# A change to a kernel

A Trainium2 kernel in Tile for eight cores. Each change is traced through the code before it is run; then its result is given, and at the end why.

## The inputs

From the reference program:

~~~python
D_MODEL = 1024
BATCH = 1
SEQ = 1024
DEPTH = 1
CHUNK = 64
HEAD_DIM = 64
SB_HEADS = 8
SB_WIDTH = SB_HEADS * HEAD_DIM
SW_Q_HEADS = 8
SW_KV_HEADS = 2
SW_GROUP = SW_Q_HEADS // SW_KV_HEADS
SW_WIDTH = SW_Q_HEADS * HEAD_DIM
SW_KV_WIDTH = SW_KV_HEADS * HEAD_DIM
WINDOW = 128
WINDOW_CHUNKS = WINDOW // CHUNK
Q_BLOCK = 128
N_BRANCH = 2
IN_WIDTH = 3 * SB_WIDTH + SW_WIDTH + 2 * SW_KV_WIDTH + N_BRANCH * D_MODEL
IN_SPLITS = (SB_WIDTH, 2 * SB_WIDTH, 3 * SB_WIDTH,
             3 * SB_WIDTH + SW_WIDTH,
             3 * SB_WIDTH + SW_WIDTH + SW_KV_WIDTH,
             3 * SB_WIDTH + SW_WIDTH + 2 * SW_KV_WIDTH,
             3 * SB_WIDTH + SW_WIDTH + 2 * SW_KV_WIDTH + D_MODEL)
PEER_HEADS = 8
PEER_NKEYS = 128
PEER_EXPERTS = PEER_NKEYS * PEER_NKEYS
PEER_QDIM = 256
PEER_HALF = PEER_QDIM // 2
PEER_TOPK = 16
PEER_BLOCK = 128
RMS_EPS = 1e-6
kernel_name = 'hybrid_sb_swa_peer_adaln_block'
_drawn_inputs = setup_float32
def setup_float32(seed: int = 0) -> dict:
    key = jax.random.key(0)
    ks = jax.random.split(key, 16)
    f32 = jnp.float32
    d = D_MODEL
    return {
        'x': jax.random.normal(ks[0], (BATCH, SEQ, d), f32),
        'c': jax.random.normal(ks[1], (BATCH, d), f32),
        'w_ada': jax.random.normal(ks[2], (DEPTH, d, 6 * d), f32) * d ** -0.5,
        'b_ada': jax.random.normal(ks[3], (DEPTH, 6 * d), f32) * 0.01,
        'norm1_g': 1.0 + 0.02 * jax.random.normal(ks[4], (DEPTH, d), f32),
        'w_in': jax.random.normal(ks[5], (DEPTH, d, IN_WIDTH), f32) * d ** -0.5,
        'sb_proj': jax.random.normal(ks[6], (DEPTH, SB_WIDTH, d), f32) * SB_WIDTH ** -0.5,
        'sw_proj': jax.random.normal(ks[7], (DEPTH, SW_WIDTH, d), f32) * SW_WIDTH ** -0.5,
        'sw_sinks': jax.random.normal(ks[8], (DEPTH, SW_Q_HEADS), f32),
        'w_out': jax.random.normal(ks[9], (DEPTH, d, d), f32) * d ** -0.5,
        'norm2_g': 1.0 + 0.02 * jax.random.normal(ks[10], (DEPTH, d), f32),
        'peer_wq': jax.random.normal(ks[11], (DEPTH, d, PEER_HEADS * PEER_QDIM), f32) * d ** -0.5,
        'peer_sub_keys': jax.random.normal(ks[12], (DEPTH, PEER_HEADS, 2, PEER_NKEYS, PEER_HALF), f32) * PEER_HALF ** -0.5,
        'peer_u': jax.random.normal(ks[13], (DEPTH, PEER_EXPERTS, d), f32) * d ** -0.5,
        'peer_v': jax.random.normal(ks[14], (DEPTH, PEER_EXPERTS, d), f32) * PEER_HEADS ** -0.5,
        'final_g': 1.0 + 0.02 * jax.random.normal(ks[15], (d,), f32),
    }
def setup_float32(seed=0):
    import zlib
    import numpy as np
    out = dict(_drawn_inputs(seed))
    spreads = {}
    factors = {'b_ada': 3.125,
     'norm1_g': 3.929,
     'sw_sinks': 187.392,
     'norm2_g': 10.487,
     'final_g': 22.541}
    for name, (base, spread) in spreads.items():
        noise = np.random.default_rng([zlib.crc32(name.encode()), seed]).standard_normal(out[name].shape)
        drawn = base * np.exp(spread * noise) if base else spread * noise
        out[name] = jnp.asarray(drawn.astype(out[name].dtype))
    for name, factor in factors.items():
        out[name] = (out[name] * factor).astype(out[name].dtype)
    return out
def setup_inputs():
    return {k: jnp.asarray(v).astype(jnp.bfloat16) for k, v in setup_float32(0).items()}
~~~

## The kernel

This version passes the check below. Parts that the changes do not touch are left out, as marked.

~~~python
from concourse import mybir
import concourse.bass as bass
BF = mybir.dt.bfloat16
H = mybir.dt.float16
F = mybir.dt.float32
FR = mybir.dt.float32r
I32 = mybir.dt.int32
A = mybir.ActivationFunctionType
O = mybir.AluOpType
X = mybir.AxisListType.X
GROUPS = [list(range(8))]
NEG = -1.0e6
KB = 1024
# ... lines 14 to 25 left out
def body(tc, ins, outs, P, PS, dbg=None, stop=None):
# ... lines 27 to 29 left out
    def T(shape, dt, kb, name):
        uid[0] += 1
        return P.tile(shape, dt, name=f"{name}_{uid[0]}", tag=f"{name}_{uid[0]}", offset=int(kb * KB))
    def PA(name, dt=F):
        return PS.tile([128, 1024], dt, name=name, tag="A", bufs=2)
    def PB(name, dt=F):
        return PS.tile([128, 512 if dt == F else 1024], dt, name=name, tag="B", bufs=2)
    def P1(name, tag, dt=F):
        return PS.tile([128, 512 if dt == F else 1024], dt, name=name, tag=tag, bufs=1)
    def exchange(out, in_, **kw):
        with tc.collective(replica_groups=GROUPS, shared_outs=[out], sems=1) as cc:
            (r,) = cc.sems
            inc = cc.remote_dma_broadcast_einops(out, in_, remote_sem=r, **kw)
            cc.wait_inc(r, inc, acquire=[out])
    ident = T([128, 128], BF, 168, "ident")
    identh = T([128, 128], H, 168.25, "identh")
    identf = T([128, 128], F, 168.5, "identf")
    sbmask = T([128, 128], BF, 169, "sbmask")
    swbias = T([128, 256], BF, 169.25, "swbias")
    iota_b = T([128, 128], BF, 169.75, "iota_b")
    modT = T([128, 8, 6], F, 170, "modT")
    smallv = T([128, 128], F, 170.25, "smallv")
    fg_b = T([128, 1024], BF, 170.75, "fg_b")
    g1_b = T([128, 1024], F, 172.75, "g1_b")
    E16 = T([16, 2, 8, 128], FR, 176.75, "E16")
    x1 = T([128, 1024], F, 184.75, "x1")
    xown = T([128, 1024], BF, 188.75, "xown")
# ... lines 57 to 61 left out
    cvec = T([128, 8], BF, 166, "cvec")
    bada = T([1, 768], BF, 0, "bada")
    gb16 = T([8, 2, 128], BF, 1.5, "gb16")
    sink1 = T([128, 1], BF, 167.75, "sink1")
    wada = T([128, 8, 768], BF, 96, "wada")
    xb = T([128, 8, 1024], BF, 80, "xb")
    wb = T([128, 8, 640], BF, 128, "wb")
    wf = T([128, 8, 640], H, 138, "wf")
# ... lines 70 to 88 left out
    nhalf, phalf = smallv[:, 112:120], smallv[:, 120:128]
# ... lines 90 to 92 left out
    g.affine_select(identf[:], onesf[:], pattern=[[-1, 128]], compare_op=O.is_equal, fill=0.0, base=0, channel_multiplier=1)
    v.tensor_copy(ident[:], identf[:])
    v.tensor_copy(identh[:], identf[:])
    g.memset(zc[:], 0.0)
    g.affine_select(mf[:], zc[:], pattern=[[-1, 128]], compare_op=O.is_gt, fill=NEG, base=0, channel_multiplier=1)
    v.tensor_copy(sbmask[:], mf[:])
    g.iota(iot[:], pattern=[[1, 128]], base=0, channel_multiplier=0, allow_small_or_imprecise_dtypes=True)
    v.tensor_copy(iota_b[:], iot[:])
    for w in range(2):
        v.tensor_copy(E16[:, w, :, :], identf[0:16, 8 * w:8 * w + 8].unsqueeze(2).to_broadcast([16, 8, 128]))
    for h in range(8):
        g.memset(slopes[:, h:h + 1], -8.0 * 2.0 ** (-(h + 1)))
    nc.sync.dma_start(out=slope[:], in_=slopes[:, bass.ds(pid, 1)])
    g.iota(nidx[:], pattern=[[1, 128]], base=0, channel_multiplier=0)
    off = 0
    for a in range(8):
        n = 16 // (a + 1)
        g.iota(payl[:, off:off + n], pattern=[[1, n]], base=16 * a, channel_multiplier=0)
        off += n
    g.iota(payl[:, 42:50], pattern=[[16, 8]], base=128, channel_multiplier=0)
    with tc.high_priority(offset=-300):
        g.iota(d0[:], pattern=[[-1, 256]], base=128, channel_multiplier=1, allow_small_or_imprecise_dtypes=True)
        v.tensor_scalar(d1[:], d0[:], -1.0, None, op0=O.mult)
        v.tensor_tensor(d0[:], d0[:], d1[:], O.max)
        v.tensor_scalar(d0[:], d0[:], slope[:, 0:1], None, op0=O.mult)
        v.memset(d0[0:64, 0:64], NEG)
        v.memset(d0[0:64, 192:256], NEG)
        v.memset(d0[64:128, 0:128], NEG)
        v.tensor_copy(swbias[:], d0[:])
    csf = T([128, 8], F, 166.25, "csf")
    csh = T([128, 8], H, 166.5, "csh")
    one1 = T([1, 1], H, 166.75, "one1")
    mymod = T([128, 6], F, 167, "mymod")
    s.activation(csf[:], cvec[:], A.Silu)
    v.tensor_copy(csh[:], csf[:])
    v.memset(one1[:], 1.0)
    ps_m = PB("ps_m")
    for j in range(6):
        for k in range(8):
            pe.matmul(ps_m[:, j:j + 1], wada[:, k, j * 128:(j + 1) * 128], csh[:, k:k + 1], start=(k == 0), stop=False)
        pe.matmul(ps_m[:, j:j + 1], bada[0:1, j * 128:(j + 1) * 128], one1[:], start=False, stop=True)
    v.tensor_copy(mymod[:], ps_m[:, 0:6])
    exchange(modT[:], mymod[:], repeat="R p j -> S p R j")
    mod = modT[:].rearrange("p r j -> p (r j)")
    wi = ins["w_in"][0].rearrange("(k p) n -> p k n", p=128)
    v.tensor_copy(wb[0:1, 0, 0:1], mymod[0:1, 0:1])
    for c0, n, src in ((0, 64, pid * 64 + 1536), (64, 64, pid * 64), (128, 64, kvh * 64 + 2048), (192, 64, pid * 64 + 512),
                       (256, 64, pid * 64 + 1024), (320, 64, kvh * 64 + 2176), (384, 128, pid * 128 + 2304), (512, 128, pid * 128 + 3328)):
        nc.sync.dma_start(out=wb[:, :, c0:c0 + n], in_=wi[:, :, bass.ds(src, n)])
    urs = []
    uv = ins["peer_u"][0].rearrange("(a p) d -> p a d", p=128)
    for q in range(4):
        ur = T([128, 4, 1024], BF, (64, 72, 96, 104)[q], "ur")
        nc.sync.dma_start(out=ur[:], in_=uv[:, 4 * q:4 * q + 4, :])
        urs.append(ur)
    nc.sync.dma_start(out=xown[:], in_=ins["x"][0, bass.ds(pid * 128, 128), :])
    nc.sync.dma_start(out=fg_b[:], in_=ins["final_g"][:].unsqueeze(0).to_broadcast([128, 1024]))
    ps_g = PB("ps_g", BF)
    for i in range(2):
        pe.transpose(ps_g[:, i * 8:i * 8 + 8], gb16[0:8, i, :], ident[0:8, 0:8])
    v.tensor_copy(gvec[:].rearrange("p a k -> p (a k)"), ps_g[:, 0:16])
    a1, a2 = smallv[:, 32:40], smallv[:, 40:48]
    v.scalar_tensor_tensor(a1, mod[:, 8:16], 1.0, gvec[:, 0, :], O.add, O.mult)
    v.scalar_tensor_tensor(a2, mod[:, 32:40], 1.0, gvec[:, 1, :], O.add, O.mult)
    xT = T([128, 8, 1024], BF, 112, "xT")
    jk = T([128, 1024], BF, 8, "jk")
    jk2 = T([128, 1024], BF, 10, "jk2")
    ssc = smallv[:, 0:8]
    cs16 = smallv[:, 8:24]
    rstd_c, std_c = smallv[:, 8:16], smallv[:, 16:24]
    for a in range(8):
        if a % 4 == 3:
            v.scalar_tensor_tensor(jk2[:], xb[:, a, :], 1.0, xb[:, a, :], O.mult, O.mult, accum_out=ssc[:, a:a + 1])
        else:
            s.activation(jk[:], xb[:, a, :], A.Square, accum_out=ssc[:, a:a + 1])
    for a in range(8):
        pt = P1("pt", "CD"[a % 2], BF)
        for k in range(8):
            pe.transpose(pt[:, k * 128:(k + 1) * 128], xb[:, a, k * 128:(k + 1) * 128], ident[:])
        (s.copy if a == 7 else v.tensor_copy)(xT[:, :, a * 128:(a + 1) * 128], pt[:].rearrange("p (k t) -> p k t", k=8))
# ... lines 173 to 179 stand in the diff
        pe.matmul(ps_b1[0:2, 0:256], sh[:, k, :], wb[:, k, 0:256], start=(k == 0), stop=(k == 7))
# ... lines 181 to 188 stand in the diff
    pe.transpose(ps_t[0:16, 0:128], cs16, identf[:])
    row16 = T([16, 128], FR, 3, "row16")
    v.tensor_copy(row16[:], ps_t[0:16, 0:128])
    rstd_b = T([128, 1024], F, 80, "rstd_b")
    std_r = T([2, 1024], FR, 84, "std_r")
    for n in range(2):
        ps_r, ps_s = P1("ps_r", "C"), P1("ps_s", "D")
        for b in range(4):
            bs = slice(b * 128, (b + 1) * 128)
            pe.matmul(ps_r[:, bs], E16[:, 0, 4 * n + b, :], row16[:], start=True, stop=True)
            pe.matmul(ps_s[:, bs], E16[:, 1, 4 * n + b, :], row16[:], start=True, stop=True)
        s.copy(rstd_b[:, n * 512:(n + 1) * 512], ps_r[:])
        v.tensor_copy(std_r[:, n * 512:(n + 1) * 512], ps_s[0:2, :])
    ps_t2 = PB("ps_t2")
    pe.transpose(ps_t2[0:8, 0:128], mod[:, 16:24], identf[:])
    row8 = T([16, 128], FR, 167.5, "row8")
    row8f = T([16, 128], F, 3.5, "row8f")
    v.memset(row8f[:], 0.0)
    v.tensor_copy(row8f[0:8, :], ps_t2[0:8, 0:128])
    v.tensor_copy(row8[:], row8f[:])
    for n in range(2):
        ps_g1 = PB("ps_g1")
        for a in range(4):
# ... lines 212 to 328 stand in the diff
        if i % 2 == 0:
# ... lines 330 to 335 stand in the diff
        nc.sync.dma_start(out=projs[i][:], in_=ins[n][0].rearrange("(q p) n -> p q n", p=128))
# ... lines 337 to 343 stand in the diff
    for q in range(4):
        nc.sync.dma_start(out=wqs[q // 2][:, :, (q % 2) * 512:(q % 2 + 1) * 512], in_=wqv[:, :, q * 512:(q + 1) * 512])
    keyT = T([128, 16, 128], FR, 148, "keyT")
    for q in range(2):
        pk = P1("pk", "C", BF)
# ... lines 349 to 398 stand in the diff
        return
    qf = T([128, 16, 128], FR, 4, "qf")
    sc = T([128, 16, 128], F, 12, "sc")
    sci = sc[:].bitcast(I32)
    sc2 = T([128, 16, 128], F, 20, "sc2")
    tv = T([128, 8, 2, 16], F, 28, "tv")
    tvf = tv[:].rearrange("p h q a -> p (h q) a")
    for q in range(4):
        pq = PB("pq")
        for i in range(4):
            hp = q * 4 + i
            for k in range(8):
                pe.matmul(pq[:, i * 128:(i + 1) * 128], wqs[hp // 8][:, k, (hp % 8) * 128:(hp % 8 + 1) * 128], h2h[:, k, :], start=(k == 0), stop=(k == 7))
        s.copy(qf[:, q * 4:q * 4 + 4, :].rearrange("p a b -> p (a b)"), pq[:])
        psc = PB("psc")
        for i in range(4):
            hp = q * 4 + i
            pe.matmul(psc[:, i * 128:(i + 1) * 128], qf[:, hp, :], keyT[:, hp, :], start=True, stop=True)
        v.scalar_tensor_tensor(
            sci[:, q * 4:q * 4 + 4, :], psc[:].bitcast(I32).rearrange("p (a b) -> p a b", a=4), -128,
            nidx[:].unsqueeze(1).to_broadcast([128, 4, 128]), O.bitwise_and, O.bitwise_or)
        for hp in range(q * 4, q * 4 + 4):
            v.max(tvf[:, hp, 0:8], sc[:, hp, :])
            v.match_replace(sc2[:, hp, :], tvf[:, hp, 0:8], sc[:, hp, :], -1e30)
            v.max(tvf[:, hp, 8:16], sc2[:, hp, :])
    ii = T([128, 256], I32, 29, "ii")
    idxf = T([128, 8, 2, 16], F, 30, "idxf")
    v.tensor_single_scalar(ii[:], tv[:].bitcast(I32).rearrange("p h q a -> p (h q a)"), 127, O.bitwise_and)
    v.tensor_copy(idxf[:].rearrange("p h q a -> p (h q a)"), ii[:])
    cand = T([128, 8, 50], F, 4, "cand")
    cand2 = T([128, 8, 50], F, 5.75, "cand2")
    off = 0
    for a in range(8):
        n = 16 // (a + 1)
        v.tensor_tensor(cand[:, :, off:off + n], tv[:, :, 0, a:a + 1].to_broadcast([128, 8, n]), tv[:, :, 1, 0:n], O.add)
        off += n
    v.tensor_tensor(cand[:, :, 42:50], tv[:, :, 0, 8:16], tv[:, :, 1, 0:1].to_broadcast([128, 8, 8]), O.add)
    candi = cand[:].bitcast(I32)
    v.scalar_tensor_tensor(candi, candi, -256, payl[:].unsqueeze(1).to_broadcast([128, 8, 50]), O.bitwise_and, O.bitwise_or)
    bv = T([128, 8, 16], F, 7.5, "bv")
    for h in range(8):
        v.max(bv[:, h, 0:8], cand[:, h, :])
        v.match_replace(cand2[:, h, :], bv[:, h, 0:8], cand[:, h, :], -1e30)
        v.max(bv[:, h, 8:16], cand2[:, h, :])
    ex = T([128, 8, 16], F, 8, "ex")
    gd = smallv[:, 96:104]
    v.tensor_tensor(ex[:], bv[:], bv[:, :, 0:1].to_broadcast([128, 8, 16]), O.subtract)
    s.activation(ex[:], ex[:], A.Exp)
    v.tensor_reduce(gd, ex[:], X, O.add)
    v.reciprocal(gd, gd)
    ijg = T([128, 3, 128], F, 10.5, "ijg")
    v.tensor_tensor(ijg[:, 2, :].rearrange("p (h k) -> p h k", h=8), ex[:], gd.unsqueeze(2).to_broadcast([128, 8, 16]), O.mult)
    bi = T([128, 2, 128], I32, 8.5, "bi")
    rk = T([128, 2, 128], F, 9.5, "rk")
    bvi = bv[:].bitcast(I32).rearrange("p h k -> p (h k)")
    v.tensor_single_scalar(bi[:, 0, :], bvi, 0xF0, O.bitwise_and)
    v.tensor_single_scalar(bi[:, 1, :], bvi, 0x0F, O.bitwise_and)
    v.tensor_copy(rk[:], bi[:])
    sel = T([128, 16, 128], BF, 12, "sel")
    for w in range(2):
        rv = rk[:, w, :].rearrange("p (h k) -> p h k", h=8)
        for a in range(16):
            v.scalar_tensor_tensor(
                sel[:, a, :].rearrange("p (h k) -> p h k", h=8), rv, float(16 * a if w == 0 else a),
                idxf[:, :, w, a:a + 1].to_broadcast([128, 8, 16]), O.is_equal, O.mult)
        v.tensor_tensor(sel[:, 0:8, :], sel[:, 0:8, :], sel[:, 8:16, :], O.add)
        v.tensor_tensor(sel[:, 0:4, :], sel[:, 0:4, :], sel[:, 4:8, :], O.add)
        v.tensor_tensor(sel[:, 0:2, :], sel[:, 0:2, :], sel[:, 2:4, :], O.add)
        v.tensor_tensor(ijg[:, w, :], sel[:, 0, :], sel[:, 1, :], O.add)
    ijgT = T([128, 3, 128], F, 166, "ijgT")
    pij = PB("pij")
    for w in range(3):
        pe.transpose(pij[:, w * 128:(w + 1) * 128], ijg[:, w, :], identf[:])
    v.tensor_copy(ijgT[:].rearrange("p a b -> p (a b)"), pij[:, 0:384])
    Vs = [T([128, 8, 1024], BF, 64, "V"), T([128, 8, 1024], BF, 96, "V")]
    vv = ins["peer_v"][0].rearrange("(a p) d -> p a d", p=128)
    for q in range(4):
        nc.sync.dma_start(out=Vs[q // 2][:, (q % 2) * 4:(q % 2) * 4 + 4, :], in_=vv[:, q * 4:q * 4 + 4, :])
    gS = [T([128, 16, 512], H, 112, "gS"), T([128, 16, 512], H, 80, "gS")]
    grecv = [T([128, 8, 16, 64], H, 144, "grecv"), T([128, 8, 16, 64], H, 128, "grecv")]
    for hf in range(2):
        gsend = T([128, 8, 16, 64], H, 16 * hf, "gsend")
        gsv = gsend[:].rearrange("p s i t -> p (s i) t")
        for tg in range(16):
            oa = T([128, 4, 128], H, 160 + 1 * (tg % 3), "oa")
            ob = T([128, 4, 128], H, 163 + 1 * (tg % 3), "ob")
            for u in range(4):
                t = hf * 64 + tg * 4 + u
                v.tensor_scalar(oa[:, u, :], iota_b[:], ijgT[:, 0, t:t + 1], ijgT[:, 2, t:t + 1], op0=O.is_equal, op1=O.mult)
                (g if u % 2 else v).tensor_scalar(ob[:, u, :], iota_b[:], ijgT[:, 1, t:t + 1], None, op0=O.is_equal)
            pg = PB("pg1")
            for u in range(4):
                pe.matmul(pg[:, u * 128:(u + 1) * 128], ob[:, u, :], oa[:, u, :], start=True, stop=True)
            dst = gsv[:, :, tg * 4:tg * 4 + 4].rearrange("p n t -> p t n")
            s.copy(dst, pg[:].rearrange("p (t n) -> p t n", t=4))
        if hf == 0:
            exchange(grecv[0][:], gsend[:], rearrange="R p S i t -> S p R i t")
    for hf in range(2):
        for e in range(0, 16, 2):
            pS = PA("pS")
            for b in range(2):
                o = pS[:, b * 512:(b + 1) * 512].rearrange("p (r t) -> p r t", r=8)
                for k in range(8):
                    pe.matmul(o, UT[:, e + b, k, :], every[:, :, k, hf * 64:hf * 64 + 64], start=(k == 0), stop=(k == 7))
            s.activation(gS[hf][:, e:e + 2, :].rearrange("p e t -> p (e t)"), pS[:], A.Gelu)
    exchange(grecv[1][:], gsend[:], rearrange="R p S i t -> S p R i t")
    ov = outs[0][0].rearrange("(r h t) d -> h t r d", r=8, h=2)
    def weigh(hf):
        for e in range(16):
            w = gS[hf][:, e, :].rearrange("p (r t) -> p r t", r=8)
            v.tensor_tensor(w, w, grecv[hf][:, :, e, :], O.mult)
    x2s = [T([128, 1024], F, 160, "x2")] * 2
    ofs = [T([128, 1024], BF, 164, "of")] * 2
    xgs = [T([128, 1024], F, 32, "xg")] * 2
    s3 = smallv[:, 104:112]
    oalls = [T([128, 8, 1024], BF, 40, "oall")] * 2
    def produce(hf, gq):
        ysend = T([128, 8, 2, 64], H, 8 * hf + 2 * gq, "ysend")
        yr = T([128, 8, 2, 64], H, 16 + 8 * hf + 2 * gq, "yr")
        for b in range(2):
            dt = 2 * gq + b
            pV = P1("pV", "CD"[b])
            for e in range(16):
                pe.matmul(pV[:], Vs[e // 8][:, e % 8, dt * 128:(dt + 1) * 128], gS[hf][:, e, :], start=(e == 0), stop=(e == 15))
            dst = ysend[:, :, b, :]
            src = pV[:].rearrange("p (r t) -> p r t", r=8)
            if b == 0:
                v.tensor_scalar(dst, src, mod[:, 40 + dt:41 + dt], None, op0=O.mult)
            else:
                s.activation(dst, src, A.Copy, scale=mod[:, 40 + dt:41 + dt])
        exchange(yr[:], ysend[:], rearrange="R p S k t -> S p R k t")
        return yr
    def consume(hf, gq, yr):
        hs = slice(hf * 64, hf * 64 + 64)
        cs = slice(gq * 256, (gq + 1) * 256)
        x2, of, xg, oall = x2s[hf], ofs[hf], xgs[hf], oalls[hf]
        for w in (4, 2, 1):
            v.tensor_tensor(yr[:, 0:w], yr[:, 0:w], yr[:, w:2 * w], O.add)
        po = PB("po", H)
        for b in range(2):
            pe.transpose(po[hs, b * 128:(b + 1) * 128], yr[:, 0, b, :], identh[:])
        v.tensor_tensor(x2[hs, cs], po[hs, 0:256], x1[hs, cs], O.add)
        s.activation(of[hs, cs], x2[hs, cs], A.Square, scale=1.0 / 32.0, accum_out=s3[hs, gq:gq + 1])
        v.tensor_tensor(xg[hs, cs], x2[hs, cs], fg_b[hs, cs], O.mult)
        if gq == 3:
            v.tensor_reduce(s3[hs, 4:5], s3[hs, 0:4], X, O.add)
            v.tensor_scalar(s3[hs, 4:5], s3[hs, 4:5], 1e-6, None, op0=O.add)
            g.tensor_tensor(s3[hs, 4:5], s3[hs, 4:5], smallv[hs, 112:113], O.pow)
            v.tensor_scalar(of[hs, 0:640], xg[hs, 0:640], s3[hs, 4:5], None, op0=O.mult)
            s.activation(of[hs, 640:1024], xg[hs, 640:1024], A.Copy, scale=s3[hs, 4:5])
# ... lines 549 to 556 stand in the diff
                yr = produce(hf, gq)
                if held is not None:
                    consume(*held)
                else:
                    weigh(1)
                held = (hf, gq, yr)
        consume(*held)
~~~

## The check

Each version is built for the chip and then run in the instruction-level simulator with its race detector on. The run must end, and the outputs must be finite and agree with the reference within bounds. A version can fail by a data race, a semaphore race, a deadlock, NaN or inf, wrong values, a read of memory that it has not written, or a refusal by the build. The simulator fills memory that was never written with NaN and refuses most reads of bytes that still belong to an earlier tile. Tile gives a tile its slot at its first write; tiles of one tag take their slots in the order in which the code first writes them, while other ready work may be reordered; a deadlock over slots is found when the kernel is built.

## Change 1, to the kernel above

~~~diff
--- before.py
+++ after.py
@@ -173,7 +173,7 @@
     sh = T([128, 8, 2], BF, 167.25, "sh")
     v.tensor_copy(sh[:, :, 0], mod[:, 0:8])
     v.tensor_tensor(sh[:, :, 1], mod[:, 0:8], sh[:, :, 0], O.subtract)
-    bias2 = T([2, 640], FR, 88, "bias2")
+    bias2 = T([2, 384], FR, 88, "bias2")
     ps_b1, ps_b2 = PB("ps_b1"), PB("ps_b2")
     for k in range(8):
         v.tensor_scalar(wf[:, k, 0:256], wb[:, k, 0:256], a1[:, k:k + 1], None, op0=O.mult)
@@ -181,8 +181,14 @@
     v.tensor_copy(bias2[:, 0:256], ps_b1[0:2, 0:256])
     for k in range(8):
         v.tensor_scalar(wf[:, k, 256:640], wb[:, k, 256:640], a1[:, k:k + 1], None, op0=O.mult)
-        pe.matmul(ps_b2[0:2, 0:384], sh[:, k, :], wb[:, k, 256:640], start=(k == 0), stop=(k == 7))
-    v.tensor_copy(bias2[:, 256:640], ps_b2[0:2, 0:384])
+        pe.matmul(ps_b2[0:2, 0:128], sh[:, k, :], wb[:, k, 256:384], start=(k == 0), stop=(k == 7))
+    v.tensor_copy(bias2[:, 256:384], ps_b2[0:2, 0:128])
+    gbias = smallv[:, 24:26]
+    ps_b3 = PB("ps_b3")
+    for j in range(2):
+        for k in range(8):
+            pe.matmul(ps_b3[:, j:j + 1], wb[:, k, 384 + 128 * j:512 + 128 * j], sh[:, k, 0:1], start=(k == 0), stop=(k == 7))
+    v.tensor_scalar(gbias, ps_b3[:, 0:2], 0.5, None, op0=O.mult)
     v.tensor_scalar(cs16.rearrange("p (a b) -> p a b", a=2), ssc.unsqueeze(1).to_broadcast([128, 2, 8]), 1.0 / 1024.0, 1e-6, op0=O.mult, op1=O.add)
     g.tensor_tensor(cs16, cs16, smallv[:, 112:128], O.pow)
     ps_t = PB("ps_t")
@@ -212,117 +218,131 @@
             pe.matmul(ps_g1[:, a * 128:(a + 1) * 128], E16[:, 0, 4 * n + a, :], row8[:], start=True, stop=True)
         s.mul(g1_b[:, n * 512:(n + 1) * 512], ps_g1[:], 0.5)
     qT = T([128, 1024], FR, 148, "qT")
-    kT = T([128, 1024], FR, 152, "kT")
+    kT = [T([128, 1024], FR, 184.75, "kT"), T([128, 1024], FR, 152, "kT")]
+    v.memset(kT[0][64:128, :].bitcast(F), 0.0)
+    v.memset(kT[1][0:64, :].bitcast(F), 0.0)
     for n in (1, 0):
         pp = PA("pp")
-        for i, dst in ((1, kT), (0, qT)):
+        for i in (1, 0):
             o = pp[:, i * 512:(i + 1) * 512]
             for k in range(8):
                 pe.matmul(o, wf[:, k, i * 128:(i + 1) * 128], xT[:, k, n * 512:(n + 1) * 512], start=(k == 0), stop=False)
             pe.matmul(o, bias2[:, i * 128:(i + 1) * 128], std_r[:, n * 512:(n + 1) * 512], start=False, stop=True)
-            v.tensor_tensor(dst[:, n * 512:(n + 1) * 512], o, rstd_b[:, n * 512:(n + 1) * 512], O.mult)
+            ns = slice(n * 512, (n + 1) * 512)
+            if i == 0:
+                v.tensor_tensor(qT[:, ns], o, rstd_b[:, ns], O.mult)
+            else:
+                for b, ks in ((1, slice(64, 128)), (0, slice(0, 64))):
+                    v.tensor_tensor(kT[b][ks, ns], o[ks], rstd_b[ks, ns], O.mult)
     def zmm(j):
         z = PA("z")
         W = 128 * (j + 1)
         for n in range((W + 511) // 512):
             c0, c1 = n * 512, min(W, n * 512 + 512)
-            pe.matmul(z[:, c0:c1], qT[64:128, j * 128:(j + 1) * 128], kT[64:128, c0:c1], start=True, stop=True, skip_group_check=True)
+            pe.matmul(z[:, c0:c1], qT[:, j * 128:(j + 1) * 128], kT[1][:, c0:c1], start=True, stop=True, skip_group_check=True)
             if c1 == W:
                 pe.matmul(z[:, W - 128:W], ident[:], sbmask[:], start=False, stop=True, skip_group_check=True)
         return z, W
-    Ls = {}
-    loff = 8 * KB
-    for j in range(7, -1, -1):
-        z, W = zmm(j)
-        L = T([128, W], F, loff / KB, "L")
-        loff += W * 4
-        s.activation(L[:], z[:, 0:W], A.Softplus, scale=0.125)
-        v.tensor_tensor_scan(L[:, ::-1], L[:, ::-1], L[:, ::-1], 0.0, O.add, O.max)
-        Ls[j] = L
     sinkc = smallv[:, 48:49]
     v.tensor_copy(sinkc, sink1[:])
     mx, nm, den, es = smallv[:, 56:64], smallv[:, 64:72], smallv[:, 72:80], smallv[:, 80:88]
     pw = T([128, 8, 256], H, 0, "pw")
-    for hf in range(2):
-        scw = PA("scw")
-        sv = scw[:].rearrange("p (a n) -> p a n", n=256)
-        for b in range(4):
-            a = hf * 4 + b
-            qb = qT[0:64, a * 128:(a + 1) * 128]
-            if a == 0:
-                pe.matmul(sv[:, b, 0:128], qb, kT[0:64, 0:128], start=True, stop=True, skip_group_check=True)
-                pe.matmul(sv[:, b, 128:256], qb, kT[0:64, 0:128], start=False, stop=True, skip_group_check=True)
-            else:
-                pe.matmul(sv[:, b, :], qb, kT[0:64, (a - 1) * 128:(a + 1) * 128], start=(b % 2 == 0), stop=True, skip_group_check=True)
-            pe.matmul(sv[:, b, :], ident[:], swbias[:], start=False, stop=True, skip_group_check=True)
-        if hf == 0:
-            v.memset(sv[:, 0, 0:128], 8 * NEG)
-        hs = slice(hf * 4, hf * 4 + 4)
-        v.tensor_reduce(mx[:, hs], sv[:, :, :], X, O.max)
-        v.tensor_scalar(mx[:, hs], mx[:, hs], 0.125, sinkc, op0=O.mult, op1=O.max)
-        v.tensor_scalar(nm[:, hs], mx[:, hs], -1.0, None, op0=O.mult)
-        for b in range(4):
-            a = hf * 4 + b
-            s.activation(pw[:, a, :], sv[:, b, :], A.Exp, bias=nm[:, a:a + 1], scale=0.125, accum_out=den[:, a:a + 1])
-    s.activation(es, nm, A.Exp, bias=sinkc, scale=1.0)
-    v.tensor_tensor(den, den, es, O.add)
-    v.reciprocal(den, den)
-    for a in range(8):
-        v.tensor_scalar(pw[:, a, :], pw[:, a, :], den[:, a:a + 1], None, op0=O.mult)
+    pT = T([128, 8, 256], H, 4, "pT")
     vt = T([128, 8, 128], H, 156, "vt")
-    for a in range(8):
+    gs = T([128, 8, 2, 128], H, 158, "gs")
+    gr = T([128, 8, 2, 128], H, 162, "gr")
+    yT = T([128, 1024], H, 92, "yT")
+    ybuf = T([128, 8, 128], H, 94, "ybuf")
+    UT = T([128, 16, 8, 128], BF, 32, "UT")
+    Ls, zs, ats, scs = {}, {}, {}, {}
+    def first(j):
+        off = 8 * KB + 512 * sum(range(j + 2, 9))
+        z, W = zmm(j)
+        Ls[j] = T([128, W], F, off / KB, "L")
+        s.activation(Ls[j][:], z[:, 0:W], A.Softplus, scale=0.125)
+    def scan(j):
+        L = Ls[j]
+        v.tensor_tensor_scan(L[:, ::-1], L[:, ::-1], L[:, ::-1], 0.0, O.add, O.max)
+    def second(j):
+        zs[j] = zmm(j)
+    def weights(j):
+        z, W = zs[j]
+        L = Ls[j]
+        v.scalar_tensor_tensor(L[:], z[:, 0:W], 0.125, L[:], O.mult, O.subtract)
+        ats[j] = T([128, 1024], H, 26.5 + 2 * (j % 2), "at")
+        s.activation(ats[j][:, 0:W], L[:], A.Exp)
+    def values(a):
         pv = PB("pv")
         for k in range(8):
             pe.matmul(pv[:, 0:128], xT[:, k, a * 128:(a + 1) * 128], wf[:, k, 256:384], start=(k == 0), stop=False)
         pe.matmul(pv[:, 0:128], std_r[:, a * 128:(a + 1) * 128], bias2[:, 256:384], start=False, stop=True)
         s.activation(vt[:, a, :], pv[:, 0:128], A.Copy, scale=rstd_c[:, a:a + 1])
-    yT = T([128, 1024], H, 92, "yT")
-    ybuf = T([128, 8, 128], H, 94, "ybuf")
-    pT = T([128, 8, 256], H, 4, "pT")
-    for hf in (1, 0):
+    def window(q):
+        scw = P1("scw", "CD"[q % 2])
+        sv = scw[:].rearrange("p (a n) -> p a n", n=256)
+        scs[q] = sv
+        for b in range(2):
+            a = 2 * q + b
+            qb = qT[:, a * 128:(a + 1) * 128]
+            if a == 0:
+                pe.matmul(sv[:, b, 0:128], qb, kT[0][:, 0:128], start=True, stop=True, skip_group_check=True)
+                pe.matmul(sv[:, b, 128:256], qb, kT[0][:, 0:128], start=False, stop=True, skip_group_check=True)
+            else:
+                pe.matmul(sv[:, b, :], qb, kT[0][:, (a - 1) * 128:(a + 1) * 128], start=(b == 0), stop=True, skip_group_check=True)
+            pe.matmul(sv[:, b, :], ident[:], swbias[:], start=False, stop=True, skip_group_check=True)
+    def wmax(q):
+        sv = scs[q]
+        if q == 0:
+            v.memset(sv[:, 0, 0:128], 8 * NEG)
+        hs = slice(2 * q, 2 * q + 2)
+        v.tensor_reduce(mx[:, hs], sv[:, :, :], X, O.max)
+        v.tensor_scalar(mx[:, hs], mx[:, hs], 0.125, sinkc, op0=O.mult, op1=O.max)
+        v.tensor_scalar(nm[:, hs], mx[:, hs], -1.0, None, op0=O.mult)
+    def wexp(q):
+        for b in range(2):
+            a = 2 * q + b
+            s.activation(pw[:, a, :], scs[q][:, b, :], A.Exp, bias=nm[:, a:a + 1], scale=0.125, accum_out=den[:, a:a + 1])
+    def wnorm(hf):
+        hs = slice(hf * 4, hf * 4 + 4)
+        s.activation(es[:, hs], nm[:, hs], A.Exp, bias=sinkc, scale=1.0)
+        v.tensor_tensor(den[:, hs], den[:, hs], es[:, hs], O.add)
+        v.reciprocal(den[:, hs], den[:, hs])
+        for a in range(hf * 4, hf * 4 + 4):
+            v.tensor_scalar(pw[:, a, :], pw[:, a, :], den[:, a:a + 1], None, op0=O.mult)
+    def wturn(hf):
         pt2 = PB("pt2", H)
         for b in range(8):
             pe.transpose(pt2[:, b * 128:(b + 1) * 128], pw[:, hf * 4 + b // 2, (b % 2) * 128:(b % 2 + 1) * 128], identh[:])
         v.tensor_copy(pT[:, hf * 4:hf * 4 + 4, :].rearrange("p a n -> p (a n)"), pt2[:])
-    for j in range(7, -1, -1):
-        z, W = zmm(j)
-        L = Ls[j]
-        v.scalar_tensor_tensor(L[:], z[:, 0:W], 0.125, L[:], O.mult, O.subtract)
-        at = T([128, 1024], H, 26.5 + 2 * (j % 2), "at")
-        s.activation(at[:, 0:W], L[:], A.Exp)
+    def turn(j):
+        W = 128 * (j + 1)
         pt = PB("pt", H)
         for i in range(j + 1):
-            pe.transpose(pt[:, i * 128:(i + 1) * 128], at[:, i * 128:(i + 1) * 128], identh[:])
+            pe.transpose(pt[:, i * 128:(i + 1) * 128], ats[j][:, i * 128:(i + 1) * 128], identh[:])
         atT = T([128, 1024], H, 144 + 2 * (j % 2), "atT")
         (s.copy if j % 2 else v.tensor_copy)(atT[:, 0:W], pt[:, 0:W])
-        if j % 4 == 3:
-            py = P1("py", "D")
-            for a in range(j, j - 4, -1):
-                o = py[64:128, (a % 4) * 128:(a % 4 + 1) * 128]
-                if a > 0:
-                    pe.matmul(o, vt[:, a - 1, 64:128], pT[:, a, 0:128], start=True, stop=False)
-                pe.matmul(o, vt[:, a, 64:128], pT[:, a, 128:256], start=(a == 0), stop=True)
+        return atT
+    def outs_sb(j, atT, py):
         for i in range(j + 1):
             pe.matmul(py[0:64, (j % 4) * 128:(j % 4 + 1) * 128], vt[:, i, 0:64], atT[:, i * 128:(i + 1) * 128], start=(i == 0), stop=(i == j))
-        if j % 4 == 0:
-            s.copy(yT[:, j * 128:(j + 4) * 128], py[:])
-    gs = T([128, 8, 2, 128], H, 158, "gs")
-    gr = T([128, 8, 2, 128], H, 162, "gr")
-    for n in range(2):
-        for j in range(2):
-            pv = P1("pvg", "C")
-            cs = slice(384 + 128 * j, 512 + 128 * j)
-            ts = slice(n * 512, (n + 1) * 512)
-            for k in range(8):
-                pe.matmul(pv[:], wf[:, k, cs], xT[:, k, ts], start=(k == 0), stop=False)
-            pe.matmul(pv[:], bias2[:, cs], std_r[:, ts], start=False, stop=True)
-            gt = T([128, 512], F, 184.75 + 2 * j, "gt")
-            v.tensor_tensor(gt[:], pv[:], rstd_b[:, ts], O.mult)
-            s.activation(gs[:, 4 * n:4 * n + 4, j, :], gt[:].rearrange("p (a t) -> p a t", a=4), A.Tanh, scale=0.5)
-    exchange(gr[:], gs[:], rearrange="R p S j t -> S p R j t")
-    UT = T([128, 16, 8, 128], BF, 32, "UT")
-    for i in range(16):
-        pu = P1("pu", "C", BF)
+    def outs_sw(hf, py):
+        for a in range(hf * 4, hf * 4 + 4):
+            o = py[64:128, (a % 4) * 128:(a % 4 + 1) * 128]
+            if a > 0:
+                pe.matmul(o, vt[:, a - 1, 64:128], pT[:, a, 0:128], start=True, stop=False)
+            pe.matmul(o, vt[:, a, 64:128], pT[:, a, 128:256], start=(a == 0), stop=True)
+    def gates(i):
+        n, j = i // 2, i % 2
+        pv = PB("pvg")
+        cs = slice(384 + 128 * j, 512 + 128 * j)
+        ts = slice(n * 512, (n + 1) * 512)
+        for k in range(8):
+            pe.matmul(pv[:], wf[:, k, cs], xT[:, k, ts], start=(k == 0), stop=(k == 7))
+        gt = T([128, 512], H, 136 + j, "gt")
+        v.tensor_tensor(gt[:], pv[:], rstd_b[:, ts], O.mult)
+        s.activation(gs[:, 4 * n:4 * n + 4, j, :], gt[:].rearrange("p (a t) -> p a t", a=4), A.Tanh, bias=gbias[:, j:j + 1], scale=0.5)
+    def uturn(i, tag="C"):
+        pu = P1("pu", tag, BF)
         for k in range(8):
             pe.transpose(pu[:, k * 128:(k + 1) * 128], urs[i // 4][:, i % 4, k * 128:(k + 1) * 128], ident[:])
         dst = UT[:, i, :, :].rearrange("p k e -> p (k e)")
@@ -330,6 +350,85 @@
             v.tensor_copy(dst, pu[:])
         else:
             s.copy(dst, pu[:])
+    E = mybir.EngineType
+    ordered = dict(engines={E.PE, E.DVE, E.Activation, E.Pool})
+    with tc.manual_schedule(**ordered):
+        first(7)
+        first(6)
+        scan(7)
+        values(7)
+        first(5)
+        scan(6)
+        values(6)
+        first(4)
+        scan(5)
+        values(5)
+        window(3)
+        first(3)
+        scan(4)
+        window(2)
+        values(4)
+        first(2)
+        wmax(3)
+        wmax(2)
+        values(3)
+        first(1)
+        scan(3)
+        values(2)
+        first(0)
+        scan(2)
+        second(7)
+        values(1)
+        scan(1)
+        second(6)
+        values(0)
+        weights(7)
+        wexp(3)
+        wexp(2)
+        scan(0)
+        window(1)
+        window(0)
+        gates(0)
+        weights(6)
+        wmax(1)
+        wmax(0)
+        wnorm(1)
+        for j in range(7, -1, -1):
+            if j % 4 == 3:
+                py = P1("py", "D") if j == 3 else None
+            if j == 6:
+                wturn(1)
+            if j == 5:
+                wturn(0)
+                py = P1("py", "D")
+                outs_sb(7, held[7], py)
+                outs_sb(6, held[6], py)
+                outs_sw(1, py)
+            if j == 7:
+                held = {}
+            if j > 1:
+                second(j - 2)
+            held[j] = turn(j)
+            if j == 7:
+                wexp(1)
+                wexp(0)
+                wnorm(0)
+            if j > 1:
+                weights(j - 2)
+            if 5 <= j:
+                gates(8 - j)
+            elif j > 0:
+                uturn(4 - j)
+            if j < 6:
+                outs_sb(j, held[j], py)
+            if j == 3:
+                outs_sw(0, py)
+            if j % 4 == 0:
+                s.copy(yT[:, j * 128:(j + 4) * 128], py[:])
+        exchange(gr[:], gs[:], rearrange="R p S j t -> S p R j t")
+        exchange(ybuf[:], yT[:].rearrange("p (a t) -> p a t", t=128), rearrange="R p S t -> S p R t")
+        for i in range(4, 9):
+            uturn(i, "CD"[i % 2])
     projs = [T([128, 4, 1024], BF, 128, "projs"), T([128, 4, 1024], BF, 176.75, "projs")]
     wo = T([128, 8, 1024], BF, 112, "wo")
     for i, n in enumerate(("sb_proj", "sw_proj")):
@@ -337,7 +436,6 @@
     nc.sync.dma_start(out=wo[:], in_=ins["w_out"][0].rearrange("(k p) n -> p k n", p=128))
     kraw = T([128, 16, 128], BF, 144, "kraw")
     nc.sync.dma_start(out=kraw[:], in_=ins["peer_sub_keys"][0].rearrange("h q n c -> n (h q) c"))
-    exchange(ybuf[:], yT[:].rearrange("p (a t) -> p a t", t=128), rearrange="R p S t -> S p R t")
     wqs = [T([128, 8, 1024], BF, 64, "wq"), T([128, 8, 1024], BF, 96, "wq")]
     wqv = ins["peer_wq"][0].rearrange("(k p) n -> p k n", p=128)
     v.tensor_copy(wqs[0][0:1, 0, 0:1], ybuf[0:1, 0, 0:1])
@@ -349,50 +447,55 @@
         for i in range(8):
             pe.transpose(pk[:, i * 128:(i + 1) * 128], kraw[:, q * 8 + i, :], ident[:])
         s.copy(keyT[:, q * 8:q * 8 + 8, :].rearrange("p a b -> p (a b)"), pk[:])
-    ys = T([128, 2, 4, 128], H, 84, "ys")
-    for i in range(2):
-        yv = ybuf[64 * i:64 * i + 64].rearrange("p (q b) t -> p b q t", b=2)
-        v.tensor_copy(ys[0:64, i], yv[:, 0])
-        s.copy(ys[64:128, i], yv[:, 1])
-    m1 = T([128, 8, 128], F, 8, "m1")
-    m2 = T([128, 8, 128], F, 12, "m2")
-    mT = T([128, 8, 128], H, 16, "mT")
-    psm = [PA("psA"), PA("psB")]
-    for n in range(2):
-        r4 = slice(n * 4, n * 4 + 4)
-        for i, mm in ((0, m1), (1, m2)):
-            for r in range(4 * n, 4 * n + 4):
-                for q in range(4):
-                    pe.matmul(psm[i][:, r * 128:(r + 1) * 128], projs[i][:, q, r * 128:(r + 1) * 128], ys[:, i, q, :], start=(q == 0), stop=(q == 3))
-            v.scalar_tensor_tensor(mm[:, r4, :], gr[:, r4, i, :], 1.0, psm[i][:, n * 512:(n + 1) * 512].rearrange("p (r t) -> p r t", r=4), O.add, O.mult)
-        v.tensor_tensor(mT[:, r4, :], m1[:, r4, :], m2[:, r4, :], O.add)
-    ss2 = smallv[:, 88:92]
-    xn2 = T([128, 1024], H, 18, "xn2")
-    for n in range(2):
-        cs = slice(n * 512, (n + 1) * 512)
-        pso = PB("pso")
-        for k in range(8):
-            pe.matmul(pso[:], mT[:, k, :], wo[:, k, cs], start=(k == 0), stop=(k == 7))
-        v.tensor_tensor(x1[:, cs], pso[:], g1_b[:, cs], O.mult)
-        v.tensor_tensor(x1[:, cs], x1[:, cs], xown[:, cs], O.add)
-        s.activation(xn2[:, cs], x1[:, cs], A.Square, scale=1.0 / 32.0, accum_out=ss2[:, n:n + 1])
-    h2h = T([128, 8, 128], H, 156, "h2h")
-    v.scalar_tensor_tensor(ss2[:, 2:3], ss2[:, 0:1], 1e-6, ss2[:, 1:2], O.add, O.add)
-    g.tensor_tensor(ss2[:, 2:3], ss2[:, 2:3], smallv[:, 112:113], O.pow)
-    for n in range(2):
-        cs = slice(n * 512, (n + 1) * 512)
-        v.tensor_scalar(xn2[:, cs], x1[:, cs], ss2[:, 2:3], None, op0=O.mult)
-        ph = PB("ph", H)
-        for k in range(4):
-            kk = n * 4 + k
-            pe.transpose(ph[:, k * 128:(k + 1) * 128], xn2[:, kk * 128:(kk + 1) * 128], identh[:])
-            src = ph[:, k * 128:(k + 1) * 128]
-            if k % 2 == 0:
-                v.tensor_scalar(h2h[:, kk, :], src, a2[:, kk:kk + 1], mod[:, 24 + kk:25 + kk], op0=O.mult, op1=O.add)
-            else:
-                s.activation(h2h[:, kk, :], src, A.Identity, bias=mod[:, 24 + kk:25 + kk], scale=a2[:, kk:kk + 1])
+    with tc.manual_schedule(**ordered):
+        ys = T([128, 2, 4, 128], H, 84, "ys")
+        for i in range(2):
+            yv = ybuf[64 * i:64 * i + 64].rearrange("p (q b) t -> p b q t", b=2)
+            v.tensor_copy(ys[0:64, i], yv[:, 0])
+            s.copy(ys[64:128, i], yv[:, 1])
+        m1 = T([128, 8, 128], F, 8, "m1")
+        m2 = T([128, 8, 128], F, 12, "m2")
+        mT = T([128, 8, 128], H, 16, "mT")
+        psm = [PA("psA"), PA("psB")]
+        for n in range(2):
+            r4 = slice(n * 4, n * 4 + 4)
+            for i, mm in ((0, m1), (1, m2)):
+                for r in range(4 * n, 4 * n + 4):
+                    for q in range(4):
+                        pe.matmul(psm[i][:, r * 128:(r + 1) * 128], projs[i][:, q, r * 128:(r + 1) * 128], ys[:, i, q, :], start=(q == 0), stop=(q == 3))
+                v.scalar_tensor_tensor(mm[:, r4, :], gr[:, r4, i, :], 1.0, psm[i][:, n * 512:(n + 1) * 512].rearrange("p (r t) -> p r t", r=4), O.add, O.mult)
+            v.tensor_tensor(mT[:, r4, :], m1[:, r4, :], m2[:, r4, :], O.add)
+        ss2 = smallv[:, 88:92]
+        xn2 = T([128, 1024], H, 18, "xn2")
+        for n in range(2):
+            cs = slice(n * 512, (n + 1) * 512)
+            pso = PB("pso")
+            for k in range(8):
+                pe.matmul(pso[:], mT[:, k, :], wo[:, k, cs], start=(k == 0), stop=(k == 7))
+            v.tensor_tensor(x1[:, cs], pso[:], g1_b[:, cs], O.mult)
+            v.tensor_tensor(x1[:, cs], x1[:, cs], xown[:, cs], O.add)
+            s.activation(xn2[:, cs], x1[:, cs], A.Square, scale=1.0 / 32.0, accum_out=ss2[:, n:n + 1])
+        for i in range(9, 13):
+            uturn(i, "CD"[i % 2])
+        h2h = T([128, 8, 128], H, 156, "h2h")
+        v.scalar_tensor_tensor(ss2[:, 2:3], ss2[:, 0:1], 1e-6, ss2[:, 1:2], O.add, O.add)
+        g.tensor_tensor(ss2[:, 2:3], ss2[:, 2:3], smallv[:, 112:113], O.pow)
+        for n in range(2):
+            cs = slice(n * 512, (n + 1) * 512)
+            v.tensor_scalar(xn2[:, cs], x1[:, cs], ss2[:, 2:3], None, op0=O.mult)
+            ph = PB("ph", H)
+            for k in range(4):
+                kk = n * 4 + k
+                pe.transpose(ph[:, k * 128:(k + 1) * 128], xn2[:, kk * 128:(kk + 1) * 128], identh[:])
+                src = ph[:, k * 128:(k + 1) * 128]
+                if k % 2 == 0:
+                    v.tensor_scalar(h2h[:, kk, :], src, a2[:, kk:kk + 1], mod[:, 24 + kk:25 + kk], op0=O.mult, op1=O.add)
+                else:
+                    s.activation(h2h[:, kk, :], src, A.Identity, bias=mod[:, 24 + kk:25 + kk], scale=a2[:, kk:kk + 1])
     every = T([128, 8, 8, 128], H, 128, "every")
     exchange(every[:], h2h[:], repeat="R p k t -> S p R k t")
+    for i in range(13, 16):
+        uturn(i, "CD"[i % 2])
     if stop == "x1":
         for n_, t_ in (("d_x1", x1), ("d_q", qT), ("d_k", kT), ("d_gr", gr), ("d_yb", ybuf)):
             dbg(n_, t_)
@@ -549,8 +652,7 @@
             exchange(oall[hs], of[hs, :], repeat="R p n -> S p R n")
             nc.sync.dma_start(out=ov[hf], in_=oall[hs])
     weigh(0)
-    E = mybir.EngineType
-    with tc.manual_schedule(engines={E.PE, E.DVE, E.Activation, E.Pool}):
+    with tc.manual_schedule(**ordered):
         held = None
         for hf in range(2):
             for gq in range(4):
~~~

### Trace

1. Hunks in order.
 - Hunk 1: `bias2` shrinks to `[2, 384]` FR at 88 KB.
 - Hunk 2: `ps_b2` keeps 128 columns. A new `ps_b3` (tag B) gives `gbias = smallv[:, 24:26]`.
 - Hunk 3: `kT` becomes two zero-padded tiles at 184.75 and 152. The attention, value, window, gate and `UT` work becomes functions: `L` stays at 8 to 26, `at` at 26.5 and 28.5, `atT` at 144 and 146, and `gt` moves to 136 and 137. `scw` moves from tag A to C and D, and `pvg` from C to B.
 - Hunk 4: `tc.manual_schedule(**ordered)` over PE, DVE, Activation and Pool holds these calls in a hand-made order. The two exchanges and `uturn(4..8)` follow.
 - Hunk 5: the `ybuf` exchange is removed from its old place.
 - Hunk 6: the post-attention block is put under a manual schedule, with `uturn(9..12)` inside and `uturn(13..15)` after the `every` exchange.
 - Hunk 7: the `E` definition is gone; `**ordered` is reused.

2. Gate bias. Formerly `bias2 * std_r` was added and the sum multiplied by `rstd_b`, which gives x·rstd + bias. Now the product is multiplied by `rstd_b`, and Tanh gets `bias=gbias, scale=0.5` with `gbias` = 0.5·bias, so the algebra agrees. `ps_b3[:, j:j+1]` has output feature on the partition, as `pvg` does. Does the second column's `start=True` in the same bank damage the first? The Trainium skill (PSUM) says `first_mm` clears bits and not data, and column 0's group is finished by then. Only the low half `sh[:, :, 1]` is dropped, a bf16 residual of the shift. `smallv` 24:26 lies between `cs16` (8:24) and `a1` (32:40); lines 70 to 88 are left out. Closed on the printed lines.

3. `kT`. `kT[0]` has rows 64:128 set to zero and rows 0:64 written from `o[ks]`; `kT[1]` is the reverse. A 128-row contraction with `qT` then equals the old 64-row one, since the other half multiplies zeros and `qT` is fully written for both n. `kT[0]` covers 184.75 to 188.75, the same bytes as `x1`. `x1` is first written in the later block, and `kT[0]` is last read by `window(0)`. Closed.

4. Small tiles. `L` offset for j=7 is 8 KB + 512·0; for j=6 it is +512·8 = 4096 B, exactly the size of L7 (1024·4). For j=0 it is +512·(2+…+8) = 17920 B, and with 512 B more it ends at 26 KB. `at` ends at 30.5 and `UT` starts at 32. `pw` is 0 to 4, `pT` 4 to 8. No overlap. `gt` at 136 to 138 lies on `wb` (128 to 138), whose last reads are the `ps_b` matmuls and `wf` scalings before the block. Closed.

5. PSUM tags inside the ordered block.
 - Tag A: `second(7)` and `second(6)` take both slots. `weights(7)` and `weights(6)` free them before `second(5)` in trip j=7.
 - Tags C and D: `window(3)` and `window(2)` are freed by `wexp(3)` and `wexp(2)`; `window(1)` and `window(0)` follow and are freed by `wexp(1)` and `wexp(0)` in trip j=7. `py` takes D only in trip j=5, and C goes to `uturn(0)` in trip j=4.
 - Tag B: every tile is drained by the copy issued right behind it.
 No cycle here, provided the draining instructions can run; the SBUF slots decide that.

6. `atT` slots among themselves. `turn(5)` wants 146, held by `held[7]`. `outs_sb(7, held[7], py)` stands before `turn(5)` in trip j=5. `turn(4)` likewise follows `outs_sb(6, …)`. Those two uses agree.

7. What else lies at 144 to 148? `wf = T([128, 8, 640], H, 138, "wf")` takes 8·640·2 = 10240 B, so 138 to 148 KB. `atT` of j=7 is 146 to 148, inside `wf` at bytes 8192 to 10240, which hold the end of k=6 and all of k=7. Is `wf` finished by `turn(7)`? `values(7..0)` and `gates(0)` are issued before the loop. But the loop runs `if 5 <= j: gates(8 - j)`, so `gates(1)`, `gates(2)` and `gates(3)` come in trips 7, 6 and 5, each reading `wf[:, k, cs]` for k = 0..7. All three follow `held[j] = turn(j)` of trip 7. The suspicion stands.

8. The version before also wrote `atT` in code ahead of the gate loop, with the same offsets. There nothing fixed the order: the gate matmuls used tag C, needed neither `atT` nor `py`, and could be taken ahead of the `atT` copy, which waits for `wf` to be released. That freedom resolved the overlap. The new `ordered` schedule removes it on exactly the engines concerned.

9. The wait chain by hand.
 - Activation: `turn(7)` has j%2 = 1, so `s.copy(atT[:, 0:W], pt[:, 0:W])` is the first write of `atT`. It needs the bytes 146 to 148, so it waits for the release of `wf`, which depends on all accessors of `wf`, the last being the matmuls of `gates(3)`.
 - PE: in trip j=5, `outs_sb(7, held[7], py)` comes before `gates(3)`, which is issued only near the end of that trip. `outs_sb(7)` reads `atT` of j=7 and so waits for the copy.
 - Cycle: `atT` copy → `wf` release → `gates(3)` on PE → `outs_sb(7)` ahead of it on PE → `atT` copy.
 A shorter cycle also closes. `gates(1)` needs a B slot and its Tanh stands behind the blocked copy on Activation, as does `wexp(1)`, which `wnorm(0)` on DVE needs. Neither a DMA nor another engine can free `wf`.

10. Could the overlap be harmless instead? If the copy went ahead, it would overwrite the k=7 weights that `gates(1)` reads, so the layout cannot give a right result in this order. With slot release respected, the outcome is the cycle, and such cycles are found when the kernel is built.

11. Remaining places, briefly. `sink1` at 167.75 lies inside `row8` (167.5 to 168), but its reader `v.tensor_copy(sinkc, sink1[:])` is outside the ordered block and free to move ahead of `row8`. `wqs[1]` (96 to 112) waits for `urs[2]` and `urs[3]`, last read by `uturn(15)`. Those transposes do not need `wqs`, and the DMA is on sync, outside the ordered engines; no cycle is visible. `h2h` at 156 replaces the dead `vt`. `uturn` alternates C and D, each drained by its copy.

12. Weighing. The only certain fault is the `wf`/`atT` overlap of step 7, turned by the fixed order into the cycle of step 9. It does not depend on timing and is met while slots are assigned, before any value is computed. Wrong gate values or a stale-tile read would follow only if slot release were not enforced. The forecast is a deadlock over slots at build.

Verdict before the run: it deadlocks (chance of passing: 5 in 100).

### Result

The version deadlocked.

~~~text
concourse.bass_interp.DeadlockException: Deadlock detected!
Tile wo_92_1072 (needed by I-1075, InstDMACopy from kernel.py::436) is waiting for a slot of tag 'wo_92' (without tag= or offset=, a tile's tag is its name) of pool 'sb' (bufs=1); live tiles on the bytes of that tag's free slots: xT_41_280.
Tile wq_94_1078 (needed by I-1082, InstDMACopy from kernel.py::443) is waiting for a slot of tag 'wq_94' (without tag= or offset=, a tile's tag is its name) of pool 'sb' (bufs=1); live tiles on the bytes of that tag's free slots: ur_37_264, ur_38_266.
Tile wq_95_1079 (needed by I-1083, InstDMACopy from kernel.py::443) is waiting for a slot of tag 'wq_95' (without tag= or offset=, a tile's tag is its name) of pool 'sb' (bufs=1); live tiles on the bytes of that tag's free slots: ur_39_268, ur_40_270.
Tile atT_73_764 (needed by I-765, InstTensorCopy from kernel.py::323) is waiting for a slot of tag 'atT_73' (without tag= or offset=, a tile's tag is its name) of pool 'sb' (bufs=1); live tiles on the bytes of that tag's free slots: wf_24_125.
Tile pt2_792 (needed by I-793, InstMatmult from kernel.py::315) is waiting for a slot of tag 'B' of pool 'ps' (bufs=2); all of that tag's slots are held by pt_755, pvg_780.
If the tiles on a line above must be live at the same time, raise bufs= for their tag or give some of them another tag.
If tiles on the same bytes must be live at the same time, give one of them other bytes, for example with offset= or a larger ring window.
Core 0, ins I-766, InstActivation from kernel.py::304 deadlocked waiting for instruction I-765, InstTensorCopy from kernel.py::323 to start in instruction I-766
Core 0, ins I-767, InstActivation from kernel.py::304 deadlocked waiting for instruction I-766, InstActivation from kernel.py::304 to start in instruction I-767
Core 0, ins I-768, InstActivation from kernel.py::304 deadlocked waiting for instruction I-767, InstActivation from kernel.py::304 to start in instruction I-768
[cut]
~~~

## Trying a fix

Steps 7 and 9 found it: `atT_73` (I-765) waits on `wf_24`, and I-766 queues behind it; `pvg_780` and `pt_755` hold tag B against `pt2_792`. A repair can take `atT` off `wf`. Dead `wb` has 132 to 136 free, keeping the ordered sequence unchanged.

~~~diff
--- before.py
+++ after.py
@@ -320,5 +320,5 @@
         for i in range(j + 1):
             pe.transpose(pt[:, i * 128:(i + 1) * 128], ats[j][:, i * 128:(i + 1) * 128], identh[:])
-        atT = T([128, 1024], H, 144 + 2 * (j % 2), "atT")
+        atT = T([128, 1024], H, 132 + 2 * (j % 2), "atT")
         (s.copy if j % 2 else v.tensor_copy)(atT[:, 0:W], pt[:, 0:W])
         return atT
~~~

The two slots become 132 to 134 and 134 to 136, below `gt` at 136 and `wf` at 138. They wait only for `wb`, whose printed readers precede the block, and `projs` takes the bytes afterwards. Each slot is reused after its `outs_sb`. Tags A to D drain in order, so no second cycle is visible. Left-out uses of `smallv` 24:26 or an unordered exchange remain the risks, and values have never been computed for this version. Chance of passing: 85 in 100.

The patched version passed the check.

The pass confirms that `wf` under `atT` was the fault and that no second deadlock lay behind it; the patched version was not run on a chip. The patch cures the fault and keeps the change's order. It gives up an overlap: `projs[0]`, on 128 to 136, now also waits for the last `atT` reader. "They wait only for `wb`" leaves out the `atT` written two trips earlier. The printed code shows no other place to mend.

## Why change 1 failed

A tile written on the bytes of an older one waits for the last use of that older tile, wherever the readers stand in the code. The message shows this for `atT_73` and `wf_24`. Before the change the offsets were the same, but no manual schedule covered these lines, so the gate matmuls were free to run ahead of the copy. That freedom likely protected them.

On a chip. The build stops while the instructions are being ordered, so no program exists and nothing reaches a chip.

The trace in hindsight. The forecast was right. Step 7 decided it, by adding up `wf` to 148 KB and finding three gate calls behind `turn(7)`; step 9 closed the loop.

Step 5, "`py` takes D only in trip j=5": false, `P1("py", "D") if j == 3` takes it again. Also step 5, "every tile is drained by the copy issued right behind it": false for `pvg`, which the `gt` multiply drains, and for `gates(1)` that multiply stands on DVE behind `wnorm(0)`, whose `es` exponential is on Activation behind the blocked copy. Step 11, "`uturn` alternates C and D": false for `uturn(0)` to `uturn(3)`, which use the default C.

Step 9's main cycle through `outs_sb(7)` and `gates(3)` is real in the code, but PE stops earlier, at `wturn(1)` for tag B. Its "shorter cycle" holds the Activation and DVE part of the reported one without naming `pt2`.

The pass of the patched version settles steps 2, 3 and 4 and the `sink1` doubt for the simulator. Step 2 leaned on left-out lines for `smallv`; step 8's account of the old order is likely, not shown.

To carry over. When a freely scheduled block is put under `tc.manual_schedule`, list for each tile at a fixed offset the older tiles on its bytes, and check that none of their readers has to wait, through data, a slot or the fixed order of an engine, for its first write.
